# FFN input norm: reciprocal RMS computed at full width from a ones-matrix matmul, with the constant tiles re-laid and the shared rsqrt routine given a caller-chosen allocator

A Trainium2 kernel in Tile, reviewed for correctness before it was run.

## The reference

~~~python
import math
import jax
import jax.numpy as jnp
from jax import lax
import numpy as np
D_MODEL = 1024
BATCH = 1
SEQ = 512
DEPTH = 2
D_MIX = D_MODEL
HG_HEADS = 4
HG_DK = 64
HG_DV = 64
HG_QK = HG_HEADS * HG_DK
HG_W = HG_HEADS * HG_DV
GD_HEADS = 4
GD_DK = 128
GD_DV = 128
GD_QK = GD_HEADS * GD_DK
GD_W = GD_HEADS * GD_DV
RG_W = D_MIX - HG_W - GD_W
RG_BLOCKS = 4
RG_BD = RG_W // RG_BLOCKS
RG_C = 8.0
CONV_W = 4
D_FF = 2816
CHUNK = 64
EPS = 1e-6
SPLIT_SIZES = (HG_QK, HG_QK, HG_W, HG_W, GD_QK, GD_QK, GD_W, GD_W, GD_HEADS, GD_HEADS, RG_W, RG_W)
SPLIT_POINTS = tuple(int(p) for p in np.cumsum(SPLIT_SIZES)[:-1])
N_IN = int(sum(SPLIT_SIZES))
kernel_name = 'hybrid_hgrn2_gdn_rglru_macaron'
def rmsnorm(x, w):
    xf = x.astype(jnp.float32)
    y = xf * lax.rsqrt(jnp.mean(xf * xf, axis=-1, keepdims=True) + EPS)
    return (y * w.astype(jnp.float32)).astype(x.dtype)
def head_rmsnorm(o, w):
    return o * lax.rsqrt(jnp.mean(o * o, axis=-1, keepdims=True) + EPS) * w.astype(jnp.float32)
def l2norm(t):
    return t * lax.rsqrt(jnp.sum(t * t, axis=-1, keepdims=True) + EPS)
def causal_depthwise_conv(x, w):
    return lax.conv_general_dilated(
        x, w[:, None, :].astype(x.dtype), window_strides=(1,), padding=[(CONV_W - 1, 0)],
        dimension_numbers=('NWC', 'WIO', 'NWC'), feature_group_count=x.shape[-1])
def to_chunks(t):
    b, l, h, d = t.shape
    return t.reshape(b, l // CHUNK, CHUNK, h, d).transpose(1, 0, 3, 2, 4)
def from_chunks(t):
    n, b, h, c, d = t.shape
    return t.transpose(1, 0, 3, 2, 4).reshape(b, n * c, h, d)
def swiglu(h, w_gate, w_up, w_down):
    return (jax.nn.silu(h @ w_gate) * (h @ w_up)) @ w_down
def hgrn2_chunked(q, k, v, logf):
    qc, kc, vc, gc = to_chunks(q), to_chunks(k), to_chunks(v), to_chunks(logf)
    _, b, h, _, dk = qc.shape
    dv = vc.shape[-1]
    causal = jnp.tril(jnp.ones((CHUNK, CHUNK), dtype=bool))[:, :, None]
    def step(state, inp):
        qi, ki, vi, gi = inp
        cum = jnp.cumsum(gi, axis=2)
        diff = cum[:, :, :, None, :] - cum[:, :, None, :, :]
        decay = jnp.exp(jnp.where(causal, diff, -jnp.inf))
        scores = jnp.einsum('bhtd,bhsd,bhtsd->bhts', qi, ki, decay)
        o = (jnp.einsum('bhts,bhsv->bhtv', scores, vi)
             + jnp.einsum('bhtd,bhdv->bhtv', qi * jnp.exp(cum), state))
        last = cum[:, :, -1:, :]
        state = (state * jnp.exp(last[:, :, 0, :, None])
                 + jnp.einsum('bhsd,bhsv->bhdv', ki * jnp.exp(last - cum), vi))
        return state, o
    s0 = jnp.zeros((b, h, dk, dv), jnp.float32)
    _, o = lax.scan(step, s0, (qc, kc, vc, gc))
    return from_chunks(o)
def gated_delta_chunked(q, k, v, g, beta):
    qc, kc, vc = to_chunks(q), to_chunks(k), to_chunks(v)
    gc = to_chunks(g[..., None])[..., 0]
    bc = to_chunks(beta[..., None])[..., 0]
    _, b, h, _, dk = qc.shape
    dv = vc.shape[-1]
    incl = jnp.tril(jnp.ones((CHUNK, CHUNK), dtype=bool))
    strict = jnp.tril(jnp.ones((CHUNK, CHUNK), dtype=bool), k=-1)
    eye = jnp.eye(CHUNK, dtype=jnp.float32)
    def step(state, inp):
        qi, ki, vi, gi, bi = inp
        cum = jnp.cumsum(gi, axis=-1)
        decay = jnp.exp(jnp.where(incl, cum[..., :, None] - cum[..., None, :], -jnp.inf))
        kb = ki * bi[..., None]
        lower = jnp.where(strict, jnp.einsum('bhtd,bhsd->bhts', kb, ki) * decay, 0.0)
        rhs = jnp.concatenate([vi * bi[..., None], kb * jnp.exp(cum)[..., None]], axis=-1)
        sol = lax.linalg.triangular_solve(eye + lower, rhs, left_side=True, lower=True,
                                          unit_diagonal=True)
        u, w = sol[..., :dv], sol[..., dv:]
        v_new = u - jnp.einsum('bhtd,bhdv->bhtv', w, state)
        scores = jnp.einsum('bhtd,bhsd->bhts', qi, ki) * decay
        o = (jnp.einsum('bhtd,bhdv->bhtv', qi * jnp.exp(cum)[..., None], state)
             + jnp.einsum('bhts,bhsv->bhtv', scores, v_new))
        last = cum[..., -1:]
        state = (state * jnp.exp(last)[..., None]
                 + jnp.einsum('bhsd,bhsv->bhdv', ki * jnp.exp(last - cum)[..., None], v_new))
        return state, o
    s0 = jnp.zeros((b, h, dk, dv), jnp.float32)
    _, o = lax.scan(step, s0, (qc, kc, vc, gc, bc))
    return from_chunks(o)
def rg_lru(xc, wr, br, wi, bi, lam):
    b, l, _ = xc.shape
    xb = xc.reshape(b, l, RG_BLOCKS, RG_BD)
    r = jax.nn.sigmoid(jnp.einsum('blni,nio->blno', xb, wr.astype(jnp.float32)).reshape(b, l, RG_W)
                       + br.astype(jnp.float32))
    ig = jax.nn.sigmoid(jnp.einsum('blni,nio->blno', xb, wi.astype(jnp.float32)).reshape(b, l, RG_W)
                        + bi.astype(jnp.float32))
    log_a = -RG_C * r * jax.nn.softplus(-lam.astype(jnp.float32))
    a = jnp.exp(log_a)
    bx = jnp.sqrt(-jnp.expm1(2.0 * log_a)) * (ig * xc)
    def combine(c1, c2):
        a1, b1 = c1
        a2, b2 = c2
        return a1 * a2, a2 * b1 + b2
    _, hs = lax.associative_scan(combine, (a, bx), axis=1)
    return hs
def hybrid_mixer(h, lb, w_in, hg_norm_w, gd_conv_w, gd_a_log, gd_dt_bias, gd_norm_w,
                 rg_conv_w, rg_conv_b, rg_wr, rg_br, rg_wi, rg_bi, rg_lambda, w_out):
    b, l, _ = h.shape
    f32 = jnp.float32
    proj = (h @ w_in).astype(f32)
    (hg_q, hg_f, hg_i, hg_g, gd_q, gd_k, gd_v, gd_z, gd_b, gd_a,
     rg_x, rg_gate) = jnp.split(proj, SPLIT_POINTS, axis=-1)
    lbf = lb.reshape(HG_HEADS, HG_DK)
    q = jax.nn.silu(hg_q).reshape(b, l, HG_HEADS, HG_DK) * (HG_DK ** -0.5)
    f = lbf + (1.0 - lbf) * jax.nn.sigmoid(hg_f.reshape(b, l, HG_HEADS, HG_DK))
    o_hg = hgrn2_chunked(q, 1.0 - f, hg_i.reshape(b, l, HG_HEADS, HG_DV), jnp.log(f))
    o_hg = head_rmsnorm(o_hg, hg_norm_w) * jax.nn.silu(hg_g.reshape(b, l, HG_HEADS, HG_DV))
    qkv = jax.nn.silu(causal_depthwise_conv(jnp.concatenate([gd_q, gd_k, gd_v], axis=-1), gd_conv_w))
    cq, ck, cv = jnp.split(qkv, (GD_QK, 2 * GD_QK), axis=-1)
    cq = l2norm(cq.reshape(b, l, GD_HEADS, GD_DK)) * (GD_DK ** -0.5)
    ck = l2norm(ck.reshape(b, l, GD_HEADS, GD_DK))
    beta = jax.nn.sigmoid(gd_b)
    g = -jnp.exp(gd_a_log.astype(f32)) * jax.nn.softplus(gd_a + gd_dt_bias.astype(f32))
    o_gd = gated_delta_chunked(cq, ck, cv.reshape(b, l, GD_HEADS, GD_DV), g, beta)
    o_gd = head_rmsnorm(o_gd, gd_norm_w) * jax.nn.silu(gd_z.reshape(b, l, GD_HEADS, GD_DV))
    xc = causal_depthwise_conv(rg_x, rg_conv_w) + rg_conv_b.astype(f32)
    o_rg = rg_lru(xc, rg_wr, rg_br, rg_wi, rg_bi, rg_lambda) * jax.nn.gelu(rg_gate, approximate=True)
    y = jnp.concatenate([o_hg.reshape(b, l, HG_W), o_gd.reshape(b, l, GD_W), o_rg], axis=-1)
    return y.astype(h.dtype) @ w_out
def setup_inputs(seed: int = 0) -> dict:
    key = jax.random.key(seed)
    ks = jax.random.split(key, 32)
    f32 = jnp.float32
    def nrm(k, shape, scale):
        return jax.random.normal(k, shape, f32) * scale
    def gain(k, shape):
        return 1.0 + 0.02 * jax.random.normal(k, shape, f32)
    dt = jnp.exp(jax.random.uniform(ks[12], (DEPTH, GD_HEADS), f32, math.log(1e-3), math.log(1e-1)))
    a0 = jax.random.uniform(ks[19], (DEPTH, RG_W), f32, 0.9, 0.999) ** (1.0 / RG_C)
    return {
        'x': nrm(ks[0], (BATCH, SEQ, D_MODEL), 1.0),
        'norm_ffn1': gain(ks[1], (DEPTH, D_MODEL)),
        'ffn1_gate': nrm(ks[2], (DEPTH, D_MODEL, D_FF), D_MODEL ** -0.5),
        'ffn1_up': nrm(ks[3], (DEPTH, D_MODEL, D_FF), D_MODEL ** -0.5),
        'ffn1_down': nrm(ks[4], (DEPTH, D_FF, D_MODEL), D_FF ** -0.5),
        'norm_mix': gain(ks[5], (DEPTH, D_MODEL)),
        'w_in': nrm(ks[6], (DEPTH, D_MODEL, N_IN), D_MODEL ** -0.5),
        'hg_lb': nrm(ks[7], (DEPTH, HG_QK), 1.0),
        'hg_norm_w': gain(ks[8], (DEPTH, HG_DV)),
        'gd_conv_w': nrm(ks[9], (DEPTH, CONV_W, 2 * GD_QK + GD_W), CONV_W ** -0.5),
        'gd_a_log': jnp.log(jax.random.uniform(ks[10], (DEPTH, GD_HEADS), f32, 1.0, 16.0)),
        'gd_dt_bias': dt + jnp.log(-jnp.expm1(-dt)),
        'gd_norm_w': gain(ks[11], (DEPTH, GD_DV)),
        'rg_conv_w': nrm(ks[13], (DEPTH, CONV_W, RG_W), CONV_W ** -0.5),
        'rg_conv_b': nrm(ks[14], (DEPTH, RG_W), 0.02),
        'rg_wr': nrm(ks[15], (DEPTH, RG_BLOCKS, RG_BD, RG_BD), RG_BD ** -0.5),
        'rg_br': nrm(ks[16], (DEPTH, RG_W), 0.1),
        'rg_wi': nrm(ks[17], (DEPTH, RG_BLOCKS, RG_BD, RG_BD), RG_BD ** -0.5),
        'rg_bi': nrm(ks[18], (DEPTH, RG_W), 0.1),
        'rg_lambda': jnp.log(a0) - jnp.log1p(-a0),
        'w_out': nrm(ks[20], (DEPTH, D_MIX, D_MODEL), D_MIX ** -0.5),
        'norm_ffn2': gain(ks[21], (DEPTH, D_MODEL)),
        'ffn2_gate': nrm(ks[22], (DEPTH, D_MODEL, D_FF), D_MODEL ** -0.5),
        'ffn2_up': nrm(ks[23], (DEPTH, D_MODEL, D_FF), D_MODEL ** -0.5),
        'ffn2_down': nrm(ks[24], (DEPTH, D_FF, D_MODEL), D_FF ** -0.5),
        'norm_final': gain(ks[25], (D_MODEL,)),
    }
def reference(x, norm_ffn1, ffn1_gate, ffn1_up, ffn1_down, norm_mix, w_in, hg_lb, hg_norm_w,
              gd_conv_w, gd_a_log, gd_dt_bias, gd_norm_w, rg_conv_w, rg_conv_b, rg_wr, rg_br,
              rg_wi, rg_bi, rg_lambda, w_out, norm_ffn2, ffn2_gate, ffn2_up, ffn2_down, norm_final):
    lb_all = jnp.cumsum(jax.nn.softmax(hg_lb.astype(jnp.float32), axis=0), axis=0)
    lb_all = lb_all - lb_all[0]
    for layer in range(DEPTH):
        x = x + 0.5 * swiglu(rmsnorm(x, norm_ffn1[layer]), ffn1_gate[layer], ffn1_up[layer],
                             ffn1_down[layer])
        x = x + hybrid_mixer(rmsnorm(x, norm_mix[layer]), lb_all[layer], w_in[layer], hg_norm_w[layer],
                             gd_conv_w[layer], gd_a_log[layer], gd_dt_bias[layer], gd_norm_w[layer],
                             rg_conv_w[layer], rg_conv_b[layer], rg_wr[layer], rg_br[layer],
                             rg_wi[layer], rg_bi[layer], rg_lambda[layer], w_out[layer])
        x = x + 0.5 * swiglu(rmsnorm(x, norm_ffn2[layer]), ffn2_gate[layer], ffn2_up[layer],
                             ffn2_down[layer])
    return rmsnorm(x, norm_final)
_drawn_inputs = setup_inputs
def setup_inputs(seed=0):
    import zlib
    import numpy as np
    out = dict(_drawn_inputs(seed))
    spreads = {}
    factors = {'norm_ffn1': 3.942,
     'hg_norm_w': 29.483,
     'gd_norm_w': 21.944,
     'rg_br': 200.0,
     'rg_bi': 200.0,
     'norm_ffn2': 5.355,
     'norm_final': 22.068,
     'rg_conv_b': 53.352,
     'rg_lambda': 24.608,
     'rg_conv_w': 8.0,
     'rg_wr': 8.0,
     'rg_wi': 8.0}
    for name, (base, spread) in spreads.items():
        noise = np.random.default_rng([zlib.crc32(name.encode()), seed]).standard_normal(out[name].shape)
        drawn = base * np.exp(spread * noise) if base else spread * noise
        out[name] = jnp.asarray(drawn.astype(out[name].dtype))
    for name, factor in factors.items():
        out[name] = (out[name] * factor).astype(out[name].dtype)
    return out
~~~

## The kernel before

This version passed the check below.

Parts that the change does not touch are left out, as marked.

~~~python
import numpy as np
import concourse.bass as bass
from concourse import mybir
F32 = mybir.dt.float32
F32R = mybir.dt.float32r
I32 = mybir.dt.int32
AF = mybir.ActivationFunctionType
ALU = mybir.AluOpType
AX = mybir.AxisListType
PSUM = bass.MemoryType.PSUM
P = 128
L = 2
D = 1024
S = 512
KT = D // P
FF = 2816
FT = FF // P
NJ = S // P
THIRDS = ((0, 8), (8, 8), (16, 6))
N_GUD = [n for _, n in THIRDS]
EPS = 1e-6
NV = 264
LEVELS = (1, 2, 4, 8, 16, 32, 64)
MASKED = LEVELS[:5]
C_N1, C_NM, C_N2 = 0, 8, 16
C_CW = 24
C_RCW = C_CW + 48
C_RCB = C_RCW + 8
C_BR = C_RCB + 2
C_BI = C_BR + 2
C_LAM = C_BI + 2
C_LB = C_LAM + 2
C_HGW = C_LB + 2
C_GDW = C_HGW + 1
C_AL = C_GDW + 1
C_DT = C_AL + 4
NPC = C_DT + 4
NPAR = L * NPC + 8
K_ID = 0
K_GT = 128
K_ONE = 256
K_LE = 384
K_I16 = 512
K_I32 = 768
K_HALF = K_I32 + 128
K_LV = K_HALF + 2
NCST = K_LV + 64 * len(MASKED)
def bc(ap, n):
    return ap[:, :, None].to_broadcast([ap.shape[0], ap.shape[1], n])
class Slots:
    def __init__(self):
# ... lines 52 to 54 left out
    def due(self, w):
        event, n = w
        return event in self.at and self.now >= self.at[event] + n
    def add(self, line):
        self.sides.append([(None, 0), line])
# ... lines 60 to 73 left out
    def run(self, main):
        main = list(main)
        idle = 0
        while main or self.sides:
            for i, (need, line) in enumerate(main):
                if need is None or self.due(need):
                    del main[i]
                    for _ in line:
# ... lines 82 to 88 left out
class Trunk:
# ... lines 90 to 93 left out
    def nm(self, s):
        self.n += 1
        return f"{s}_{self.n}"
    def tile(self, pool, shape, dt, tag, bufs=None):
        kw = {} if bufs is None else {"bufs": bufs}
        return pool.tile(list(shape), dt, tag=tag, name=self.nm(tag), **kw)
    def bank(self, tag="mm", shape=(P, S)):
        if tag == "hx":
            return self.pair()[:, 0, 0:shape[1]]
        return self.tile(self.pp, shape, F32, tag, 3)
    def pair(self):
        return self.tile(self.pp, (P, 2, S), F32, "hx", 1)
    def tmp(self, shape=(P, S), tag="tmp", dt=F32):
        return self.tile(self.tp, shape, dt, tag)
    def small(self, n, tag="sm", dt=F32):
        return self.tile(self.sp, (P, n), dt, tag)
    def plan_weights(self):
        t, u = self.t, []
        for l in range(L):
            for f in range(2):
                if f == 1:
# ... lines 115 to 118 left out
                    for m in range(KT):
                        u.append((t["wout"][l, m], KT * P))
                for h, (m0, n) in enumerate(THIRDS):
                    for kind, m in ffn_order(h):
                        if kind == "gu":
# ... lines 124 to 133 left out
    def _load(self):
        src, n = self.units[len(self.loaded)]
        raw = self.tile(self.wp, (P, NWU), F32, "wraw", 3)
        self.nc.sync.dma_start(out=raw[:, 0:n], in_=src)
        self.loaded.append((raw, n))
    def begin(self):
        nc, x = self.nc, self.t["x"]
        z = self.tile(self.np_, (P, S), F32, "sq")
        nc.vector.memset(z[:, 0:S // 2], 0.0)
        ps = self.bank("mx")
        for _ in range(6):
            nc.tensor.matmul(ps[:, 0:S // 2], lhsT=z[:, 0:P], rhs=z[:, 0:S // 2], start=True, stop=True)
        half = KT * P // 2
        raws = [self.tile(self.wp, (P, NWU), F32, "wraw", 3) for _ in range(2)]
        def load(i, h, e=nc.sync):
            c = slice(h * half, (h + 1) * half)
            e.dma_start(out=raws[i][:, c], in_=self.units[i][0][:, c])
        def take(k, n=1):
            nc.sync.dma_start(out=self.x[:, k:k + n, :], in_=x[:, k:k + n, :])
        nc.scalar.dma_start(out=self.par, in_=self.t["par"])
        load(0, 0, nc.scalar)
# ... lines 155 to 173 left out
    def _split(self, j=None):
        i = len(self.ready) if j is None else j
        raw, n = self.loaded[i // 2]
        o = n // 2 * (i % 2)
        if i >= 2 * (len(self.units) - LAST):
            hi, lo = [self.tile(self.fp, (P, n // 2), F32R, f"{t}{i}") for t in ("khi", "klo")]
        else:
            hi = self.tile(self.wp, (P, NWU // 2), F32R, "whi")
            lo = self.tile(self.wp, (P, NWU // 2), F32R, "wlo")
        hi, lo, raw = hi[:, 0:n // 2], lo[:, 0:n // 2], raw[:, o:o + n // 2]
        self.nc.scalar.copy(hi, raw)
        self.nc.vector.tensor_tensor(lo, raw, hi.bitcast(F32), ALU.subtract)
        if j is None:
            self.ready.append((hi, lo))
        else:
            self.ready[j] = (hi, lo)
    def weights(self):
        i = self.used
# ... lines 192 to 195 left out
        self.used += 1
        return self.ready[2 * i:2 * i + 2]
    AHEAD_L = 2
    AHEAD_S = 2
    def behind(self, ins, last):
        if last is not None:
            info = mybir.DependencyInfo(mybir.DependencyClass.NoSync, mybir.DependencyReason.DATA)
            self.tc.add_manual_dep(ins.ins, last.ins.name, info, reason="one group at a time in a bank")
    def mm3(self, ps, w, x, order):
        for n, k in enumerate(order):
            self.mm3_step(ps, w, x, n, len(order), k)
    def mm3_step(self, ps, w, x, n, size, k):
        nc = self.nc
        half = size // 2
        i = n - half * (n // half)
        a, b = [t[:, i * P:(i + 1) * P] for t in w[n // half]]
        xh, xl = x[k]
        nc.tensor.matmul(ps, lhsT=a, rhs=xh, start=(n == 0), stop=False)
        nc.tensor.matmul(ps, lhsT=a, rhs=xl, start=False, stop=False)
        nc.tensor.matmul(ps, lhsT=b, rhs=xh, start=False, stop=(n == size - 1))
    def spare(self, i):
        return self.tile(self.ap_, (P, 4, S), F32, f"y{i}")
    def second(self, parts=(0, 1, 2, 3)):
        for i in parts:
            y = self.tile(self.ap_, (P, 4, S), F32R, f"y{i}")
            if i in (0, 3):
                for j in range(2):
                    self.Y[(0 if i == 0 else 6) + j] = (y[:, j, :], y[:, 2 + j, :])
            else:
                for j in range(4):
                    o = self.Y[2 + j] or (None, None)
                    self.Y[2 + j] = (y[:, j, :], o[1]) if i == 1 else (o[0], y[:, j, :])
    def parts(self, k, v):
        yh, yl = self.Y[k]
        self.nc.scalar.copy(yh, v)
        self.nc.vector.tensor_tensor(yl, v, yh.bitcast(F32), ALU.subtract)
    def rsqrt(self, y, v, n, scale, eps, out_scale=None):
        nc = self.nc
        u = self.small(n, "rs_u")
        nc.vector.tensor_scalar(u, v, 0.5 * scale, 0.5 * eps, ALU.mult, ALU.add)
        r = self.small(n, "rs_r")
        nc.vector.tensor_scalar(r.bitcast(I32), u.bitcast(I32), -0.5, float(0x5F3759DF - (1 << 22)),
                                ALU.mult, ALU.add)
        for i in range(2):
            h = self.small(n, "rs_s")
            nc.vector.tensor_tensor(h, r, r, ALU.mult)
            nc.vector.tensor_tensor(h, h, u, ALU.mult)
            r2 = y if i and out_scale is None else self.small(n, "rs_r")
            if i == 0:
                p = self.small(n, "rs_p")
                nc.vector.tensor_scalar(p, h, -1.5, 2.5, ALU.mult, ALU.add)
                nc.vector.tensor_tensor(h, h, p, ALU.mult)
            nc.vector.scalar_tensor_tensor(r2, h, (-1.875, -1.5)[i], r, ALU.add, ALU.mult)
            r = r2
        if out_scale is not None:
            nc.vector.tensor_scalar(y, r, out_scale, None, ALU.mult)
    def norm_begin(self):
        self.ssq = self.tile(self.np_, (P, S), F32, "ssq")
    def norm_add(self, k, c=slice(0, S)):
        nc = self.nc
        if k == 0:
            nc.scalar.activation(self.ssq, self.x[:, 0, :], AF.Square)
        else:
            sq = self.tile(self.np_, (P, S), F32, "sq")[:, c]
            nc.scalar.activation(sq, self.x[:, k, c], AF.Square)
            nc.vector.tensor_tensor(self.ssq[:, c], self.ssq[:, c], sq, ALU.add)
    def scaled(self, k, col):
        nc = self.nc
        w = self.par[:, col + k:col + k + 1]
        xh, xl = self.xh[:, k, :], self.xl[:, k, :]
        nc.scalar.activation(xh, self.x[:, k, :], AF.Copy, scale=w)
        nc.vector.scalar_tensor_tensor(xl, self.x[:, k, :], w, xh.bitcast(F32), ALU.mult, ALU.subtract)
    def norm_end(self, j0=0, n=NJ):
        rt = self.rstd(j0, n)
        return (rt,) + self.spread(rt, n)
    def rstd(self, j0, n, tag="hx"):
        nc = self.nc
        ps = self.bank(tag, (P, n))
        for j in range(n):
            nc.tensor.matmul(ps[:, j:j + 1], lhsT=self.ssq[:, (j0 + j) * P:(j0 + j + 1) * P],
                             rhs=self.one[:, 0:1], start=True, stop=True)
        rt = self.tile(self.np_, (P, NJ), F32, "rt", 2)[:, 0:n]
        self.rsqrt(rt, ps, n, 1.0 / D, EPS)
        return rt
    def spread(self, rt, n, tag="hx"):
        nc = self.nc
        hl = [self.small(n, f"sd_{t}", F32R) for t in "hl"]
        nc.vector.tensor_copy(hl[0], rt)
        nc.vector.tensor_tensor(hl[1], rt, hl[0].bitcast(F32), ALU.subtract)
        pb = self.bank(tag, (P, n * P))
        for j in range(n):
            for i in range(2):
                nc.tensor.matmul(pb[:, j * P:(j + 1) * P], lhsT=hl[i][:, j:j + 1].to_broadcast([P, P]),
                                 rhs=self.ident_r, start=(i == 0), stop=(i == 1))
        rb = self.tile(self.np_, (P, S), F32, "rb")[:, 0:n * P]
        nc.scalar.copy(rb, pb)
        return pb, rb
    def ffn(self, l, f, nxt):
        nc = self.nc
        rt, _, rb = self.norm_end()
        X = [(self.xh[:, k, :], self.xl[:, k, :]) for k in range(KT)]
        self.norm_begin()
        self.second()
        for h in range(3):
            if (l, f, h) == (0, 0, 1):
                self.rg_rates()
                self.lower_bounds()
                self.neg_rates()
            for kind, m in ffn_order(h):
                if kind == "gu":
                    pg, pu = self.bank(), self.bank("mx")
                    wg = self.weights()
                    both = l == 0 and f == 0 and m == 0
                    if both:
                        wu = self.weights()
                        for k in range(KT):
                            self.mm3_step(pg, wg, X, k, KT, k)
                            self.mm3_step(pu, wu, X, k, KT, k)
                    else:
                        self.mm3(pg, wg, X, range(KT))
                    g = self.tmp(tag="fg")
                    nc.vector.tensor_tensor(g, pg, rb, ALU.mult)
                    s = self.tmp(tag="fs")
                    nc.scalar.activation(s, g, AF.Silu)
                    if not both:
                        self.mm3(pu, self.weights(), X, range(KT))
                    u = self.tmp(tag="fu")
                    nc.vector.tensor_tensor(u, pu, rb, ALU.mult)
                    nc.vector.tensor_tensor(u, u, s, ALU.mult)
                    i = [m - m0 for m0, n in THIRDS if m0 <= m < m0 + n][0]
                    if h and m == THIRDS[h][0]:
                        late = (i, u)
                    else:
                        self.parts(i, u)
                elif nxt is None and m[0] == 2 and m[1] >= KT - LAST:
                    ws = (ws if m[1] > KT - LAST else []) + [self.weights()]
                    if m[1] == KT - 1:
                        self.last_down(ws)
                else:
                    third, mt = m
                    n = THIRDS[third][1]
                    pd = self.bank(("mm", "mx")[mt % 2])
                    self.mm3(pd, self.weights(), self.Y, range(n))
                    xm = self.x[:, mt, :]
                    nc.vector.scalar_tensor_tensor(xm, pd, 0.5, xm, ALU.mult, ALU.add)
                    if mt == KT - 1 and third < 2:
                        self.parts(*late)
                    if third == 2:
                        self.norm_add(mt)
                        if nxt is not None:
                            self.scaled(mt, nxt)
    def last_down(self, ws):
        nc = self.nc
        n = THIRDS[2][1]
        H = S // 2
        k0 = KT - LAST
        xw = self.tile(self.fp, (P, KT, S), F32, "xw")
        w = self.par[:, L * NPC:]
        out = self.t["out"]
        for k in range(k0):
            nc.scalar.activation(xw[:, k, :], self.x[:, k, :], AF.Copy, scale=w[:, k:k + 1])
        cs = (slice(0, H), slice(H, S))
        pr = self.pair()
        tok = [[pr[:, 0, :], pr[:, 1, :]], [self.bank("mx") for _ in range(2)]]
        def down(h, i):
            k, c = k0 + i, cs[h]
            pd = self.bank("mm", (P, H))
            for m in range(n):
                self.mm3_step(pd, ws[i], [(a[:, c], b[:, c]) for a, b in self.Y[0:n]], m, n, m)
# ... lines 365 to 368 left out
            self.norm_add(k, c)
            nc.scalar.activation(xw[:, k, c], xm, AF.Copy, scale=w[:, k:k + 1])
            yield
        def by_tokens(k):
            for j in range(2):
                nc.tensor.transpose(tok[j][k // 4][:, (k % 4) * P:(k % 4 + 1) * P],
                                    xw[:, k, H + j * P:H + (j + 1) * P], self.ident)
        with self.tc.manual_schedule(engines={mybir.EngineType.PE}):
            for i in range(LAST):
                for _ in down(0, i):
                    pass
            for i in range(LAST):
                line = down(1, i)
                next(line)
                if i == 2:
                    pb, _ = self.spread(rt, NJ // 2, "mx")
                    for a in range(0, KT, 2):
                        o = xw[:, a:a + 2, cs[0]]
                        nc.vector.tensor_tensor(o, o, pb[:, None, :].to_broadcast([P, 2, H]), ALU.mult)
                        (nc.sync, nc.scalar)[a // 2 % 2].dma_start(
                            out=out[:, 0, a * H:(a + 2) * H].rearrange("p (a t) -> p a t", a=2), in_=o)
                elif i == 3:
# ... lines 391 to 393 left out
                if i == 0:
                    rt = self.rstd(0, NJ // 2, "mm")
                elif i == 1:
                    for k in range(k0):
                        by_tokens(k)
            by_tokens(KT - 2)
            by_tokens(KT - 1)
            rt = self.rstd(NJ // 2, NJ // 2, "mm")
        for i in range(4):
            j, a = i % 2, i // 2
            o = self.tile(self.fp, (P, S), F32, f"ot{i}")
            if j:
                nc.vector.tensor_scalar(o, tok[j][a], rt[:, j:j + 1], None, ALU.mult)
            else:
                nc.scalar.activation(o, tok[j][a], AF.Copy, scale=rt[:, j:j + 1])
            (nc.scalar, nc.sync)[j].dma_start(out=out[:, 1, (2 * j + a) * S:(2 * j + a + 1) * S], in_=o)
    def log1pexp(self, y, v, n):
        nc = self.nc
        a = self.small(n, "sp_a")
        nc.vector.tensor_scalar(a, v, -1.0, None, ALU.mult)
        nc.vector.tensor_tensor(a, a, v, ALU.min)
        z = self.small(n, "sp_z")
        nc.scalar.activation(z, a, AF.Exp)
        q = self.small(n, "sp_q")
        nc.vector.tensor_scalar(q, z, 2.0, None, ALU.add)
        nc.vector.reciprocal(q, q)
        nc.vector.tensor_tensor(q, z, q, ALU.mult)
        w = self.small(n, "sp_w")
        nc.vector.tensor_tensor(w, q, q, ALU.mult)
        r = self.small(n, "sp_r")
        nc.vector.tensor_scalar(r, w, 2.0 / 17, 2.0 / 15, ALU.mult, ALU.add)
        for k in (13, 11, 9, 7, 5, 3, 1):
            nc.vector.tensor_tensor(r, r, w, ALU.mult)
            nc.vector.tensor_scalar(r, r, 2.0 / k, None, ALU.add)
        nc.vector.tensor_tensor(r, r, q, ALU.mult)
        m = self.small(n, "sp_m")
        nc.vector.tensor_scalar(m, v, 0.0, None, ALU.max)
        nc.vector.tensor_tensor(y, r, m, ALU.add)
    def lower_bounds(self):
        nc = self.nc
        a = [self.par[:, l * NPC + C_LB:l * NPC + C_LB + 2] for l in range(L)]
        mx = self.small(2, "lb_m")
        nc.vector.tensor_tensor(mx, a[0], a[1], ALU.max)
        e = []
        for l in range(L):
            d = self.small(2, f"lb_e{l}")
            nc.vector.tensor_tensor(d, a[l], mx, ALU.subtract)
            nc.scalar.activation(d, d, AF.Exp)
            e.append(d)
        s = self.small(2, "lb_s")
        nc.vector.tensor_tensor(s, e[0], e[1], ALU.add)
        nc.vector.reciprocal(s, s)
        for l in range(L):
            nc.vector.tensor_tensor(e[l], e[l], s, ALU.mult)
        self.lb = self.tile(self.cp, (P, 2 * L), F32, "lb")
        self.olb = self.tile(self.cp, (P, 2 * L), F32, "olb")
        c = self.small(2, "lb_c")
        nc.vector.tensor_tensor(c, e[0], e[1], ALU.add)
        nc.vector.tensor_tensor(self.lb[:, 0:2], e[0], e[0], ALU.subtract)
        nc.vector.tensor_tensor(self.lb[:, 2:4], c, e[0], ALU.subtract)
        nc.vector.tensor_scalar(self.olb, self.lb, -1.0, 1.0, ALU.mult, ALU.add)
    def rg_rates(self):
        nc = self.nc
        v = self.small(2 * L, "rr_v")
        for l in range(L):
            c = l * NPC + C_LAM
            nc.vector.tensor_scalar(v[:, 2 * l:2 * l + 2], self.par[:, c:c + 2], -1.0, None, ALU.mult)
        y = self.small(2 * L, "rr_y")
        self.log1pexp(y, v, 2 * L)
        self.rate = self.tile(self.cp, (P, 2 * L), F32, "rate")
        nc.vector.tensor_scalar(self.rate, y, -8.0, None, ALU.mult)
    def neg_rates(self):
        nc = self.nc
        self.nea = self.tile(self.cp, (P, 4 * L), F32, "nea")
# ... lines 468 to 471 left out
    def project(self, then, event=None):
        ps = self.bank()
        w = self.weights()
        for k in range(KT):
            self.mm3_step(ps, w, self.X, k, KT, k)
            if k % 2 and k < KT - 1:
                yield
        then(ps)
        if event is not None:
            self.sl.fire(event)
        yield
    def conv(self, ps, w, bias=None):
        nc = self.nc
        pad = self.tmp((P, S + 4))
        nc.gpsimd.memset(pad[:, 0:4], 0.0)
        nc.vector.tensor_tensor(pad[:, 4:], ps, self.rb, ALU.mult)
        c = self.tmp()
        if bias is None:
            nc.scalar.activation(c, pad[:, 4:], AF.Copy, scale=w[3])
        else:
            nc.scalar.activation(c, pad[:, 4:], AF.Identity, scale=w[3], bias=bias)
# ... lines 493 to 510 left out
    def mixer_in(self, l):
# ... lines 512 to 514 left out
        HV = self.tile(self.mp, (P, NJ, 256), F32, "hg_v")
        ba = self.tile(self.mp, (P, NJ, 8), F32, "ba")
# ... lines 517 to 572 left out
    def in_gd(self, l, m):
        c0 = l * NPC + C_CW + 4 * m
        def then(ps):
            if m == 0:
                self.Q = self.tile(self.mp, (P, 4, S), F32, "r_q")
# ... lines 578 to 589 left out
    def gdn_gates(self, l, ba):
# ... lines 591 to 594 left out
        self.beta = self.tile(self.mp, (P, 16), F32, "beta")
# ... lines 596 to 600 left out
        self.g = self.tile(self.mp, (P, 16), F32, "g")
# ... lines 602 to 606 left out
        parts = [self.tile(self.mp, (P, 4, S), F32R, t) for t in ("gd_v", "r_q")]
# ... lines 608 to 618 left out
        self.ex = self.tile(self.mp, (P, 3, 16), F32, "gex")
        self.nex = self.tile(self.mp, (P, 16), F32, "gnex")
        self.DT = self.tile(self.mp, (P, 16, P), F32, "DT")
# ... lines 622 to 645 left out
    def gtmp(self, shape=(P, 4, P)):
        return self.tile(self.mp, shape, F32, "gt", 4)
    def gdn_k(self):
# ... lines 649 to 651 left out
        self.Kn = self.tile(self.mp, (P, 4 * (NJ - 1), P), F32, "Kn")
        ksq = self.tile(self.mp, (P, 4, NJ), F32, "ksq")
# ... lines 654 to 674 left out
        self.bk = self.tile(self.mp, (P, 16), F32, "bk")
# ... lines 676 to 680 left out
        self.ik = self.tile(self.mp, (P, 4, NJ), F32, "ik")
# ... lines 682 to 684 left out
    def gdn_q(self):
        nc = self.nc
        qsq = self.tile(self.mp, (P, 4, NJ), F32, "qsq")
# ... lines 688 to 690 left out
        self.qe = self.tile(self.mp, (P, 16), F32, "qe")
# ... lines 692 to 702 left out
    def gdn_v(self):
        nc = self.nc
        for h in range(4):
            yield (f"gd{8 + h}", GAP)
            if h == 0:
                self.V = self.tile(self.mp, (P, 16, P), F32, "gd_v")
# ... lines 709 to 712 left out
    def gdn_solve(self):
        nc = self.nc
        LT = self.LT
        G = self.gtmp((P, 16, 16))
        dl, di = [self.tile(self.dp, (8, 16, 16, 16), F32, t) for t in ("dl", "di")]
# ... lines 718 to 723 left out
        for j in range(15):
            n = 15 - j
            t = self.tile(self.sp, (P, 16, 16), F32, "solve", 1)
# ... lines 727 to 808 left out
    def gdn_core(self):
# ... lines 810 to 814 left out
        X = self.X_
        st = None
        osq = self.tile(self.mp, (P, 16), F32, "osq")
        for c in range(NJ):
# ... lines 819 to 846 left out
            if c < NJ - 1:
# ... lines 848 to 851 left out
                s2 = self.tile(self.mp, (P, 4, P), F32, "state", bufs=2)
# ... lines 853 to 875 left out
        ro = self.tile(self.mp, (P, 16), F32, "ro")
# ... lines 877 to 903 left out
    def in_hf(self, l, i):
        nc = self.nc
        def then(ps):
            if i == 0:
                f, qk, sd = [self.tile(self.mp, (P, n), F32, t) for n, t in ((S, "hg_f"), (2 * S, "hg_qk"), (2 * S, "hg_sd"))]
            else:
                v = self.tile(self.mp, (P, 4 * S), F32, "gd_v")
                f, qk, sd = self.tile(self.mp, (P, S), F32, "hg1f"), v[:, 0:2 * S], v[:, 2 * S:]
            self.hg[i] = d = dict(f=f, qk=qk, q=qk[:, 0:S], k=qk[:, S:], sd=sd, tot=f)
            d["sc"] = self.tile(self.mp, (P, S // 2), F32, "hg_sc", bufs=2)
            nc.vector.memset(sd.rearrange("p (g t) -> p g t", t=P)[:, :, 0:96], 0.0)
            d["kk"] = f[:, 0:(NJ - 1) * P].rearrange("p (j c) -> p j c", c=P)
            d["st"] = self.tile(self.mp, (P, NJ - 1, P), F32, f"hg_st{i}")
# ... lines 917 to 930 left out
    def hgrn_level(self, i, H):
# ... lines 932 to 936 left out
        elif H > 1:
# ... lines 938 to 942 left out
            t2 = self.tile(self.mp, (P, (S // 4, S // 2)[j < 1]), F32, f"hg_t{j}{i}")[:, 0:nb]
# ... lines 944 to 949 left out
        if H <= 16:
# ... lines 951 to 961 left out
            if H == 0:
                nc.vector.tensor_tensor(d["sc"].rearrange("p (e t) -> p e t", e=2), ps[:, :, 0:NJ * n],
                                        self.i32[:, None, :].to_broadcast([P, 2, NJ * n]), ALU.mult)
                return
            m = NJ * n // H
            lv = self.lvl[:, MASKED.index(H), :].bitcast(I32).rearrange("p (m h) -> p m h", h=H)
# ... lines 968 to 970 left out
            if H == 16:
                sc = d["sc"].rearrange("p (g t) -> p g t", t=32)
                for o in range(0, P, 32):
                    nc.scalar.copy(st[o:o + 32, :, o:o + 32], sc[o:o + 32])
            return
        pt = ps.rearrange("p e (j t) -> p (e j) t", t=P)
        for j in range(NJ):
# ... lines 978 to 983 left out
        for o in range(0, P, 2 * H):
            nc.scalar.copy(st[o:o + H, :, o + H:o + 2 * H], pt[o:o + H, :, o + H:o + 2 * H])
    def hgrn_state(self, i, V):
        nc = self.nc
# ... lines 988 to 990 left out
        for j in range(NJ - 1):
            nc.tensor.transpose(ps[:, j, :], d["k"][:, j * P:(j + 1) * P], self.ident)
        nc.scalar.copy(kk, ps)
        nc.gpsimd.memset(st, 0.0)
        yield 2
        ps = self.pair()[:, 0, 0:(NJ - 1) * 64].rearrange("p (j v) -> p j v", v=64)
# ... lines 997 to 1000 left out
        for e in range(2):
            r = slice(64 * e, 64 * e + 64)
            nc.scalar.copy(st[r, 0, r], ps[r, 0, :])
            for j in range(1, NJ - 1):
                nc.vector.scalar_tensor_tensor(st[r, j, r], st[r, j - 1, r], d["tot"][r, j:j + 1], ps[r, j, :],
                                               ALU.mult, ALU.add)
    def hgrn_sum(self, i, V, osq):
# ... lines 1008 to 1020 left out
        ot = d["k"]
        nc.scalar.copy(ot, po)
        yield 2
        pt = self.pair()[:, 0, :].rearrange("p (j t) -> p j t", t=P)
        for j in range(NJ):
            nc.tensor.transpose(pt[:, j, :], ot[:, j * P:(j + 1) * P], self.ident)
        nc.scalar.copy(V[:, :, i * P:(i + 1) * P], pt)
        sq = d["q"].rearrange("p (j t) -> p j t", j=NJ)
        nc.scalar.activation(sq, pt, AF.Square)
        nc.vector.tensor_reduce(osq.rearrange("p (j h) -> p j h", h=4)[:, :, 2 * i:2 * i + 2],
                                sq.rearrange("p j (h v) -> p j h v", h=2), AX.X, ALU.add)
    def hgrn(self, i, V):
        yield (f"hq{i}", 2 + i)
        if i == 1:
            self.hgo = self.tile(self.mp, (P, 16), F32, "hg_osq")
# ... lines 1036 to 1042 left out
    def hgrn_norm(self, V):
        yield ("hg0", 0)
        yield ("hg1", 0)
        ro = self.tile(self.mp, (P, 16), F32, "hg_ro")
        self.rsqrt(ro, self.hgo, 16, 1.0 / 64, 64 * EPS)
        for j in range(NJ):
            o = V[:, j, :].rearrange("p (h v) -> p h v", h=4)
            self.nc.vector.tensor_tensor(o, o, bc(ro[:, 4 * j:4 * j + 4], 64), ALU.mult)
        self.sl.fire("hgv")
    def in_hg(self, l, i):
        def then(ps):
            g = self.hgg[i] = self.hgqk[:, S:] if i == 0 else self.tile(self.mp, (P, S), F32, "hg1f")
            self.nc.vector.tensor_tensor(g, ps, self.rb, ALU.mult)
            self.silu(g, g)
        self.hgg = getattr(self, "hgg", {})
        return self.project(then, f"hg_g{i}")
    def hgrn_out(self, l, V):
        nc = self.nc
# ... lines 1061 to 1063 left out
        for i in range(2):
# ... lines 1065 to 1068 left out
            for j in range(NJ):
                nc.tensor.transpose(pt[:, j, :], V[:, j, i * P:(i + 1) * P], self.ident)
            self.out_parts(i, pt.rearrange("p a b -> p (a b)"), self.hgg[i], self.par[:, c0 + C_HGW:c0 + C_HGW + 1])
        self.sl.fire("hgy")
    def in_rx(self, l, i):
        col = lambda c: self.par[:, l * NPC + c:l * NPC + c + 1]
        def then(ps):
            self.rx[i] = self.conv(ps, [col(C_RCW + 4 * i + j) for j in range(4)], col(C_RCB + i))
        self.rx = getattr(self, "rx", {})
        return self.project(then, f"rx{i}")
    def in_rg(self, l, i):
        def then(ps):
            if i == 0:
                v = self.tile(self.mp, (P, S), F32, "hg_f")
            else:
                self.hgqk = self.tile(self.mp, (P, 2 * S), F32, "hg_qk")
                v = self.hgqk[:, 0:S]
            self.rgl[i] = v
            self.nc.vector.tensor_tensor(v, ps, self.rb, ALU.mult)
            self.nc.scalar.activation(v, v, AF.Gelu_apprx_tanh)
        self.rgl = getattr(self, "rgl", {})
        return self.project(then, f"rg{i}")
    def rglru(self, l):
        nc = self.nc
        c0 = l * NPC
        col = lambda c: self.par[:, c0 + c:c0 + c + 1]
        yield ("merged", 0)
        ra = self.spare(1)
        r, a = ra[:, 0:2, :], ra[:, 2:4, :]
        bx = []
        for i in range(2):
            yield (f"rx{i}", GAP)
            xc = self.rx[i]
            if i == 0:
                igs = self.tile(self.mp, (P, 2, S), F32, "hg_sd")
# ... lines 1104 to 1108 left out
            for n, cb, s in ((0, C_BR, r[:, i, :]), (1, C_BI, ig)):
                nc.scalar.activation(s, pr[:, n, :], AF.Sigmoid, bias=col(cb + i))
            nc.vector.tensor_tensor(ig, ig, xc, ALU.mult)
            bx.append(ig)
            nc.vector.tensor_scalar(r[:, i, :], r[:, i, :], self.rate[:, 2 * l + i:2 * l + i + 1], None, ALU.mult)
        yield ("rg1", 0)
        nc.scalar.activation(a, r, AF.Exp)
        nc.scalar.activation(r, r, AF.Tanh, scale=-1.0)
        for i in range(2):
            a2 = self.tmp()
            nc.vector.tensor_tensor(a2, a[:, i, :], a[:, i, :], ALU.mult)
            nc.vector.scalar_tensor_tensor(r[:, i, :], a2, 1.0, r[:, i, :], ALU.add, ALU.mult)
        nc.scalar.activation(r, r, AF.Sqrt)
        for i in range(2):
            nc.vector.tensor_tensor(bx[i], bx[i], r[:, i, :], ALU.mult)
            h = r[:, i, :]
            nc.vector.tensor_tensor_scan(h, a[:, i, :], bx[i], 0.0, ALU.mult, ALU.add)
            nc.vector.tensor_tensor(bx[i], h, self.rgl[i], ALU.mult)
        self.sl.fire("rg")
        yield ("chain", 0)
        self.second((3,))
        for i in range(2):
            self.parts(6 + i, bx[i])
        yield ("hgy", 0)
        self.sl.fire("y")
    def run(self):
        tc, nc, t = self.tc, self.nc, self.t
        from contextlib import ExitStack
        with ExitStack() as es:
            pool = lambda n, b, **k: es.enter_context(tc.tile_pool(name=n, bufs=b, **k))
            self.cp = pool("const", 1)
            self.wp = pool("weights", 5)
            self.np_ = pool("norm", 1)
            self.sp = pool("small", 2)
            self.ap_ = pool("acts", 1)
            self.pp = pool("ps", 3, space=PSUM)
            self.dp = pool("dram", 2, space=bass.MemoryType.DRAM)
            self.plan_weights()
            self.x = self.tile(self.ap_, (P, KT, S), F32, "x")
            self.par = self.tile(self.cp, (P, NPAR), F32, "par")
            self.xh = self.tile(self.ap_, (P, KT, S), F32R, "xh")
            self.xl = self.tile(self.ap_, (P, KT, S), F32R, "xl")
            self.begin()
            self.one_r = self.tile(self.cp, (P, 2 * P), F32R, "cst_r")
            nc.gpsimd.dma_start(out=self.one_r, in_=t["cst"][:, 0:2 * P])
            self.ident_r, self.gt_r = self.one_r[:, K_ID:K_ID + P], self.one_r[:, K_GT:K_GT + P]
            self.ident, self.gt = self.ident_r.bitcast(F32), self.gt_r.bitcast(F32)
            cst = self.tile(self.cp, (P, NCST - 2 * P), F32, "cst")
            nc.sync.dma_start(out=cst, in_=t["cst"][:, 2 * P:])
            col = lambda k, n: cst[:, k - 2 * P:k - 2 * P + n]
            self.one, self.le, self.i32 = [col(k, P) for k in (K_ONE, K_LE, K_I32)]
            self.i16 = col(K_I16, 256).rearrange("p (a b) -> p a b", a=16)
            self.half = [col(K_HALF + i, 1) for i in range(2)]
            self.lvl = col(K_LV, 64 * len(MASKED)).rearrange("p (a b) -> p a b", b=P // 2)
            self.rgw = self.tile(self.cp, (P, L, 2, 2, P), F32, "rgw")
            nc.sync.dma_start(out=self.rgw, in_=t["rgw"])
            self.norm_begin()
            for k in range(KT):
                self.norm_add(k)
            for l in range(L):
                c0 = l * NPC
                with tc.tile_pool(name=f"f0{l}", bufs=2) as self.tp:
                    self.ffn(l, 0, c0 + C_NM)
                with tc.tile_pool(name=f"mt{l}", bufs=4) as self.tp, tc.tile_pool(name=f"mx{l}", bufs=1) as self.mp:
                    self.mixer(l, c0 + C_N2)
                with tc.tile_pool(name=f"f1{l}", bufs=2) as self.tp, tc.tile_pool(name=f"fin{l}", bufs=1) as self.fp:
                    self.ffn(l, 1, NPC + C_N1 if l + 1 < L else None)
def ffn_order(h):
    m0, n = THIRDS[h]
    o = [("gu", m0)]
    if h:
        o += [("d", (h - 1, m)) for m in range(KT)]
    o += [("gu", m) for m in range(m0 + 1, m0 + n)]
    if h == len(THIRDS) - 1:
        o += [("d", (h, m)) for m in range(KT)]
    return o
NWU = 1056
LAST = 4
Y_ORDER = (0, 1, 6, 7, 2, 3, 4, 5)
MIX_ORDER = [12, 13, 14, 15, 3, 1, 2, 0, 8, 9, 10, 11, 16, 17, 18, 19, 24, 25, 26, 27, 6, 7, 20, 21, 22, 23]
KIND = {i: ("gd", i - 8, None) for i in range(8, 20)}
KIND.update({0: ("hq", 0, None), 1: ("hq", 1, None), 2: ("hf", 0, None), 3: ("hf", 1, None)})
KIND.update({6: ("hg", 0, None), 7: ("hg", 1, None), 24: ("rx", 0, None), 25: ("rx", 1, None)})
KIND.update({26: ("rg", 0, None), 27: ("rg", 1, None)})
KIND.update({20 + h: ("z", h, "states") for h in range(4)})
GAP = 4
SOLVE = 24
def layouts(a):
# ... lines 1197 to 1216 left out
    rg = np.zeros((P, L, 2, 2, P), f)
    for n, s in enumerate(("rg_wr", "rg_wi")):
        for b in range(4):
            o = 64 * (b % 2)
# ... lines 1221 to 1223 left out
    for l in range(L):
        p = par[:, l * NPC:(l + 1) * NPC]
        for col, n in ((C_N1, "norm_ffn1"), (C_NM, "norm_mix"), (C_N2, "norm_ffn2")):
            p[:, col:col + 8] = a[n][l].reshape(8, P).T
        p[:, C_CW:C_CW + 48] = a["gd_conv_w"][l].reshape(4, 12, P).transpose(2, 1, 0).reshape(P, 48)
        p[:, C_RCW:C_RCW + 8] = a["rg_conv_w"][l].reshape(4, 2, P).transpose(2, 1, 0).reshape(P, 8)
        for col, n in ((C_RCB, "rg_conv_b"), (C_BR, "rg_br"), (C_BI, "rg_bi"), (C_LAM, "rg_lambda"), (C_LB, "hg_lb")):
            p[:, col:col + 2] = a[n][l].reshape(2, P).T
        p[:, C_HGW] = np.tile(a["hg_norm_w"][l], 2)
        p[:, C_GDW] = a["gd_norm_w"][l]
# ... lines 1234 to 1236 left out
    r["par"] = par
    cst = np.zeros((P, NCST), f)
    i = np.arange(P)
    cst[:, K_ID:K_ID + P] = np.eye(P)
    cst[:, K_ONE:K_ONE + P] = 1
    cst[:, K_LE:K_LE + P] = i[:, None] <= i[None]
    cst[:, K_GT:K_GT + P] = i[:, None] > i[None]
    cst[:, K_I16:K_I16 + 256] = np.eye(16).reshape(-1)
    s, t = i[:, None] % 32, i[None, :32]
    cst[:, K_I32:K_I32 + P] = np.tile(s == t, NJ)
    cst[:, K_HALF] = i % 32 < 16
    cst[:, K_HALF + 1] = i % 32 >= 16
    for n, H in enumerate(MASKED):
        m = (s // (2 * H) == t // (2 * H)) & (s % (2 * H) < H) & (t % (2 * H) >= H)
        m = m[:, np.nonzero(t[0] % (2 * H) >= H)[0]]
        cst[:, K_LV + n * 64:K_LV + (n + 1) * 64] = np.tile(m, NJ)
    r["cst"] = cst
    return r
def kernel(**inputs):
    import concourse.bacc as bacc
# ... lines 1257 to 1260 left out
    t = {n: nc.dram_tensor("in_" + n, a.shape, F32, kind="ExternalInput").ap() for n, a in arrays.items()}
    t["out"] = nc.dram_tensor("out_0_dram", (P, 2, KT * S // 2), F32, kind="ExternalOutput").ap()
# ... lines 1263 to 1267 left out
    b = o[:, 1].reshape(P, NJ // 2, D).transpose(1, 0, 2).reshape(S // 2, D)
    return np.concatenate([a, b])[None]
~~~

## The change

The FFN prologue used to reduce the squares to a token-major column, run the rsqrt on four columns, and broadcast the result back over the partitions with eight small matmuls and a copy. The new `norm_wide` splits the sums of squares into float32r high and low parts and multiplies both by a 128x128 matrix of ones. The total then arrives already broadcast in one PSUM bank, and `rsqrt` runs directly on [128, 512]. The ones block moves into the float32r constant tile, and `rsqrt` takes a `new` argument so that its wide temporaries live in the FFN's own pool, one buffer each.

~~~diff
--- before.py
+++ after.py
@@ -228,22 +228,22 @@
     def parts(self, k, v):
         yh, yl = self.Y[k]
         self.nc.scalar.copy(yh, v)
         self.nc.vector.tensor_tensor(yl, v, yh.bitcast(F32), ALU.subtract)
-    def rsqrt(self, y, v, n, scale, eps, out_scale=None):
-        nc = self.nc
-        u = self.small(n, "rs_u")
+    def rsqrt(self, y, v, n, scale, eps, out_scale=None, new=None):
+        nc, new = self.nc, new or self.small
+        u = new(n, "rs_u")
         nc.vector.tensor_scalar(u, v, 0.5 * scale, 0.5 * eps, ALU.mult, ALU.add)
-        r = self.small(n, "rs_r")
+        r = new(n, "rs_r")
         nc.vector.tensor_scalar(r.bitcast(I32), u.bitcast(I32), -0.5, float(0x5F3759DF - (1 << 22)),
                                 ALU.mult, ALU.add)
         for i in range(2):
-            h = self.small(n, "rs_s")
+            h = new(n, "rs_s")
             nc.vector.tensor_tensor(h, r, r, ALU.mult)
             nc.vector.tensor_tensor(h, h, u, ALU.mult)
-            r2 = y if i and out_scale is None else self.small(n, "rs_r")
+            r2 = y if i and out_scale is None else new(n, "rs_r")
             if i == 0:
-                p = self.small(n, "rs_p")
+                p = new(n, "rs_p")
                 nc.vector.tensor_scalar(p, h, -1.5, 2.5, ALU.mult, ALU.add)
                 nc.vector.tensor_tensor(h, h, p, ALU.mult)
             nc.vector.scalar_tensor_tensor(r2, h, (-1.875, -1.5)[i], r, ALU.add, ALU.mult)
             r = r2
@@ -264,11 +264,20 @@
         w = self.par[:, col + k:col + k + 1]
         xh, xl = self.xh[:, k, :], self.xl[:, k, :]
         nc.scalar.activation(xh, self.x[:, k, :], AF.Copy, scale=w)
         nc.vector.scalar_tensor_tensor(xl, self.x[:, k, :], w, xh.bitcast(F32), ALU.mult, ALU.subtract)
-    def norm_end(self, j0=0, n=NJ):
-        rt = self.rstd(j0, n)
-        return (rt,) + self.spread(rt, n)
+    def norm_wide(self):
+        nc = self.nc
+        w = lambda t, dt=F32: self.tile(self.tp, (P, S), dt, t, 1)
+        hi, lo = w("nh", F32R), w("nl", F32R)
+        nc.scalar.copy(hi, self.ssq)
+        nc.vector.tensor_tensor(lo, self.ssq, hi.bitcast(F32), ALU.subtract)
+        ps = self.bank("hx", (P, S))
+        for i, v in enumerate((hi, lo)):
+            nc.tensor.matmul(ps, lhsT=self.one_r, rhs=v, start=(i == 0), stop=(i == 1))
+        rb = self.tile(self.np_, (P, S), F32, "rb")
+        self.rsqrt(rb, ps, S, 1.0 / D, EPS, new=lambda n, t: w(t))
+        return rb
     def rstd(self, j0, n, tag="hx"):
         nc = self.nc
         ps = self.bank(tag, (P, n))
         for j in range(n):
@@ -291,9 +300,9 @@
         nc.scalar.copy(rb, pb)
         return pb, rb
     def ffn(self, l, f, nxt):
         nc = self.nc
-        rt, _, rb = self.norm_end()
+        rb = self.norm_wide()
         X = [(self.xh[:, k, :], self.xl[:, k, :]) for k in range(KT)]
         self.norm_begin()
         self.second()
         for h in range(3):
@@ -1148,16 +1157,16 @@
             self.par = self.tile(self.cp, (P, NPAR), F32, "par")
             self.xh = self.tile(self.ap_, (P, KT, S), F32R, "xh")
             self.xl = self.tile(self.ap_, (P, KT, S), F32R, "xl")
             self.begin()
-            self.one_r = self.tile(self.cp, (P, 2 * P), F32R, "cst_r")
-            nc.gpsimd.dma_start(out=self.one_r, in_=t["cst"][:, 0:2 * P])
-            self.ident_r, self.gt_r = self.one_r[:, K_ID:K_ID + P], self.one_r[:, K_GT:K_GT + P]
-            self.ident, self.gt = self.ident_r.bitcast(F32), self.gt_r.bitcast(F32)
-            cst = self.tile(self.cp, (P, NCST - 2 * P), F32, "cst")
-            nc.sync.dma_start(out=cst, in_=t["cst"][:, 2 * P:])
-            col = lambda k, n: cst[:, k - 2 * P:k - 2 * P + n]
-            self.one, self.le, self.i32 = [col(k, P) for k in (K_ONE, K_LE, K_I32)]
+            cr = self.tile(self.cp, (P, 3 * P), F32R, "cst_r")
+            nc.gpsimd.dma_start(out=cr, in_=t["cst"][:, 0:3 * P])
+            self.ident_r, self.gt_r, self.one_r = [cr[:, k:k + P] for k in (K_ID, K_GT, K_ONE)]
+            self.ident, self.gt, self.one = [v.bitcast(F32) for v in (self.ident_r, self.gt_r, self.one_r)]
+            cst = self.tile(self.cp, (P, NCST - 3 * P), F32, "cst")
+            nc.sync.dma_start(out=cst, in_=t["cst"][:, 3 * P:])
+            col = lambda k, n: cst[:, k - 3 * P:k - 3 * P + n]
+            self.le, self.i32 = [col(k, P) for k in (K_LE, K_I32)]
             self.i16 = col(K_I16, 256).rearrange("p (a b) -> p a b", a=16)
             self.half = [col(K_HALF + i, 1) for i in range(2)]
             self.lvl = col(K_LV, 64 * len(MASKED)).rearrange("p (a b) -> p a b", b=P // 2)
             self.rgw = self.tile(self.cp, (P, L, 2, 2, P), F32, "rgw")
~~~

## The check

The check is the build for the chip, then a run in the instruction-level simulator with its race detector on. The run must end, and the outputs must be finite and agree with the reference within bounds. The ways it can end:

A. it passes
B. a data race: two accesses to the same memory (SBUF, PSUM or DRAM) that nothing orders, a PSUM bank conflict among them
C. a semaphore race: a wait that different increments can meet, or an increment or clear that is not ordered with a wait and can change what the wait sees
D. deadlock or hang: instructions wait on each other for ever, whether the build finds the cycle, the simulator stops, or the run times out
E. NaN or inf turns up in an output or on the way
F. wrong values: finite, but they differ from the reference by more than the check allows
G. a read of memory that was never written or still holds another tile's data, or an access out of bounds
H. the build refuses the kernel: no space, an operand or instruction that the hardware rules do not allow, or a check of the builder such as low-precision accumulation
I. the chip stops the program with an error

## The review, before the run

**Slots of the wide temporaries (least trusted).** `w = lambda t, dt=F32: self.tile(self.tp, (P, S), dt, t, 1)` passes `bufs=1`, which overrides the default of 2 of pools `f0*` and `f1*`. `rsqrt` receives it through `new=lambda n, t: w(t)`. The tags, one by one:

- `nh`, `nl`: one tile each per call. Safe.
- `rs_u`: one tile, read in both trips. Safe.
- `rs_s`: two tiles. The first is last read by trip 0's `scalar_tensor_tensor`. The second is first written by trip 1's `tensor_tensor(h, r, r, ALU.mult)`, which reads only the newer `r`. One slot is enough.
- `rs_p`: one tile, since it sits under `if i == 0`. Safe.
- `rs_r`: two tiles. The seed is `r = new(n, "rs_r")`. In trip 0, `r2 = y if i and out_scale is None else new(n, "rs_r")` takes the else branch because `i` is 0. Trip 1 writes `y`.

The first write of the second `rs_r` tile is `nc.vector.scalar_tensor_tensor(r2, h, (-1.875, -1.5)[i], r, ALU.add, ALU.mult)`. That instruction also reads the first `rs_r` tile. It needs the only slot before it can run. The slot is released only after every accessor of the old `r`, and this instruction is one of them. Two live tiles against one slot makes the instruction wait on itself.

No reordering helps, because the cycle has a single node. The old path used `self.small` from pool `small` with two buffers, so the same code had its ping-pong pair. The first call, in layer 0 FFN 1, already contains the cycle, and the build should report it.

**SBUF space.** The six new tags cost 6 x 2 KiB = 12 KiB per partition. The tightest FFN phase is the last FFN:

- constants: about 10 KB
- weights: 33.8 KB
- norm: 6.2 KB
- small: about 3.5 KB
- acts: 81.9 KB
- `f1`: 24.6 KB
- `fin`: about 49 KB (sixteen `khi`/`klo` tiles of 1536 B, `xw` 16 KB, four `ot` tiles)

That is about 209,000 B against the roughly 208 KiB (212,992 B) the Trainium skill's SBUF page gives as usable. It fits, narrowly, with some allocations not shown.

**PSUM.** `ps = self.bank("hx", (P, S))` is 512 fp32, exactly one bank. Its two matmuls form one group with `start=(i == 0)` and `stop=(i == 1)`. Only the first `tensor_scalar` of `rsqrt` reads it, ordered by the tile dependency. Safe.

**ssq reuse.** `norm_begin()` follows `norm_wide()`. The new `ssq` waits for the copy and the subtraction that read the old one. No cycle there.

**rb.** It is first written by trip 1's last instruction, which reads `h` and `r`, not an earlier `rb`. Safe.

**Constants.** `cr` holds columns 0 to 383, and K_ID=0, K_GT=128, K_ONE=256 slice it correctly. `cst` starts at column 384, and `col` subtracts 3*P, so K_LE maps to 0. The casting DMA stays on gpsimd, as before. `self.one` as a bitcast of float32r still holds exact ones for `rstd`.

**Removed names.** `norm_end` is gone, and its `ffn` caller is changed. `rt` is not used later in `ffn`, and `last_down` makes its own. Parts of the mixer are not shown, so a remaining caller cannot be fully excluded. The meaning of `self.one_r` changed too, and no shown code relies on the old one.

**Numerics.** ones x (hi + lo) gives the sum over partitions on every row. The scale 1/D and EPS are unchanged, and the split keeps the precision. Each step of `rsqrt` is elementwise, so width does not alter it.

**Races and semaphores.** All synchronisation is generated from tile accesses, and the change adds no manual dependency.

Chances: A 5%, B 1%, C 0%, D 85%, E 1%, F 1%, G 1%, H 6%, I 0%.

Forecast: D

## The result

The version deadlocked.

~~~text
DeadlockException: Deadlock detected!
Tile rs_r_35_179 (needed by I-183, InstTensorScalarPtr from kernel.py::248) is waiting for a slot of tag 'rs_r' of pool 'f00' (bufs=1); all of that tag's slots are held by rs_r_33_174.
Tile mm_84_422 (needed by I-434, InstMatmult from kernel.py::213) is waiting for a slot of tag 'mm' of pool 'ps' (bufs=3); all of that tag's slots are held by mm_43_193, mm_54_264, mm_69_343.
Tile mx_85_423 (needed by I-472, InstMatmult from kernel.py::213) is waiting for a slot of tag 'mx' of pool 'ps' (bufs=3); all of that tag's slots are held by mx_44_194, mx_55_265, mx_70_344.
Tile wraw_108_541 (needed by I-542, InstDMACopy from kernel.py::137) is waiting for a slot of tag 'wraw' of pool 'weights' (bufs=3); all of that tag's slots are held by wraw_101_503, wraw_86_424, wraw_93_462.
Tile whi_96_468 (needed by I-470, InstTensorCopy from kernel.py::184) is waiting for a slot of tag 'whi' of pool 'weights' (bufs=5); all of that tag's slots are held by whi_79_385, whi_81_389, whi_87_426, whi_89_430, whi_94_464.
If the tiles on a line above must be live at the same time, raise bufs= for their tag or give some of them another tag.
  line 1272, in kernel: with tile.TileContext(nc) as tc:
~~~

## The repair

A later version passed the same check. Against the failing version:

~~~diff
--- before.py
+++ after.py
@@ -261,19 +261,19 @@
             nc.vector.tensor_tensor(self.ssq[:, c], self.ssq[:, c], sq, ALU.add)
     def scaled(self, k, col):
         nc = self.nc
         w = self.par[:, col + k:col + k + 1]
         xh, xl = self.xh[:, k, :], self.xl[:, k, :]
         nc.scalar.activation(xh, self.x[:, k, :], AF.Copy, scale=w)
         nc.vector.scalar_tensor_tensor(xl, self.x[:, k, :], w, xh.bitcast(F32), ALU.mult, ALU.subtract)
     def norm_wide(self):
         nc = self.nc
-        w = lambda t, dt=F32: self.tile(self.tp, (P, S), dt, t, 1)
+        w = lambda t, dt=F32: self.tile(self.tp, (P, S), dt, t, 2 if t == "rs_r" else 1)
         hi, lo = w("nh", F32R), w("nl", F32R)
         nc.scalar.copy(hi, self.ssq)
         nc.vector.tensor_tensor(lo, self.ssq, hi.bitcast(F32), ALU.subtract)
         ps = self.bank("hx", (P, S))
         for i, v in enumerate((hi, lo)):
             nc.tensor.matmul(ps, lhsT=self.one_r, rhs=v, start=(i == 0), stop=(i == 1))
         rb = self.tile(self.np_, (P, S), F32, "rb")
         self.rsqrt(rb, ps, S, 1.0 / D, EPS, new=lambda n, t: w(t))
         return rb
~~~

## Why

**Code order.** `norm_wide` calls `rsqrt` with `new=lambda n, t: w(t)`, and `w` ends in `self.tile(self.tp, (P, S), dt, t, 1)`. The last argument overrides the pool's default of two buffers. Tag `rs_r` in pool `f00` therefore has one slot.

Inside `rsqrt`, a call from `norm_wide` writes two `rs_r` tiles.

- **Holder, first in code.** `r = new(n, "rs_r")` is the seed, written by the `tensor_scalar` on `r.bitcast(I32)` before the loop.
- **Waiter, later in code.** In trip 0, `r2 = y if i and out_scale is None else new(n, "rs_r")` takes the else branch because `i` is 0. Its first write is `nc.vector.scalar_tensor_tensor(r2, h, (-1.875, -1.5)[i], r, ALU.add, ALU.mult)`.

Trip 1 makes no `rs_r` tile, because `out_scale` is None and `r2` is `y`.

**The tool's first line.** The name counter agrees with this. `rs_r_33` is the seed, one tile (`h`) takes 34, and `rs_r_35` is trip 0's `r2`. Counting down the first hunk from its start at line 228, line 248 is that `scalar_tensor_tensor`.

I-183 needs the only slot for its output. The slot is released after every accessor of `rs_r_33`, and I-183 itself reads `rs_r_33` as `r`. The waiter waits for its own completion.

**The other four lines are consequences.** I-183 never runs, so trip 1 never writes `rb`. Each `gu` step drains its banks with `nc.vector.tensor_tensor(g, pg, rb, ALU.mult)` and the matching line for `pu`. Three `gu` steps fill `mm_43`, `mm_54`, `mm_69` and `mx_44`, `mx_55`, `mx_70`, all created earlier in code than `mm_84` and `mx_85`. Those two then wait for slots that only `rb` could free. The matmuls behind them do not run, so the split weights keep the `whi` slots, the next split cannot run, and the raw weights keep the `wraw` slots.

**The repair.** One expression changes: `2 if t == "rs_r" else 1`. The two `rs_r` tiles that one instruction reads and writes now have separate slots. This cures the fault, since no call needs a third slot: each call makes exactly two, and each `ffn` call has its own pool. It costs one more 2 KiB buffer per partition.

The other tags stay at one buffer. `rs_s` is also made twice, but the second tile is first written from `r` alone, after trip 0 has finished reading the first. The passing run bears this out.

**What had nothing to do with it.** The ones-matrix matmul, the float32r split, the re-laid constants and the removal of `norm_end` are unchanged in the version that passed. The buffer counts of `mm`, `mx`, `wraw` and `whi` are unchanged too. Raising those alone would leave I-183 waiting on itself (not run).

**Not settled.** Nothing shown measures whether the wide norm is faster. Giving the seed and the second estimate different tags should also work, as the tool's hint says (not run).

## On a chip

No harm on a chip follows from this version, because the exception is raised at the exit of `TileContext` while the kernel is being built, so there is no program to run. This rests on the tool message. Nothing shown says what would happen if the two tiles were forced into one address range.

## The review in hindsight

The review was right, and the deciding step was counting live tiles per tag instead of tags per pool. It noted that `w` passes `bufs=1`, found that `rs_r` alone is made twice with both tiles in one instruction, and concluded: "Two live tiles against one slot makes the instruction wait on itself." The tool named the same tag, pool and instruction.

It also separated `rs_r` from `rs_s`, which is made twice as well but is never live twice. The repair, which raises `rs_r` only, confirms that distinction.

The space estimate, which called the fit narrow but sufficient, is consistent with the repaired version building with 2 KiB more. The open doubt about a remaining caller of `norm_end` is closed by the pass, which keeps that removal.

## What to carry to other kernels

When a shared routine is handed a new allocator or a smaller `bufs`, recount for each tag how many of its tiles are live at once, instruction by instruction. An instruction that reads one tile of a tag and makes the first write to another tile of that tag needs at least two slots, however the scheduler orders the rest. In a deadlock report with many lines, look first for a line whose waiting instruction also reads the holder. Full PSUM and weight slots elsewhere may only be the backlog behind it.
